# A change to a kernel

A Trainium2 kernel in Tile for eight cores. Each change is traced through the code before it is run; then its result is given, and at the end why.

## The reference

~~~python
import math
import jax, jax.numpy as jnp
from jax import lax
import numpy as np
D_MODEL = 1024
BATCH = 1
SEQ = 1024
DEPTH = 2
N_META = 16
BLOCK_Q = 128
N_A_LAYERS = DEPTH // 2
N_B_LAYERS = DEPTH - N_A_LAYERS
SB_HEADS = 16
SB_HEAD_DIM = D_MODEL // SB_HEADS
DIFF_HEADS = 8
DIFF_QK_DIM = D_MODEL // DIFF_HEADS // 2
DIFF_V_DIM = 2 * DIFF_QK_DIM
ROPE_DIM = DIFF_QK_DIM // 4
ROPE_THETA = 500000.0
D_FF = 4 * D_MODEL
EPS = 1e-6
kernel_name = "yoco_stickbreak_diffattn_hybrid"
def rmsnorm(x, g):
    xf = x.astype(jnp.float32)
    y = xf * lax.rsqrt(jnp.mean(xf * xf, axis=-1, keepdims=True) + EPS)
    return (y * g.astype(jnp.float32)).astype(x.dtype)
def rope_tables(T):
    inv_freq = jnp.power(ROPE_THETA, -jnp.arange(0, ROPE_DIM, 2, dtype=jnp.float32) / ROPE_DIM)
    ang = jnp.arange(T, dtype=jnp.float32)[:, None] * inv_freq[None, :]
    return jnp.cos(ang), jnp.sin(ang)
def apply_partial_rope(x, cos, sin):
    half = ROPE_DIM // 2
    x1 = x[..., :half]
    x2 = x[..., half:ROPE_DIM]
    c = cos[:, None, :]
    s = sin[:, None, :]
    return jnp.concatenate([x1 * c - x2 * s, x2 * c + x1 * s, x[..., ROPE_DIM:]], axis=-1)
def to_blocks(q):
    B, H, T, D = q.shape
    return q.reshape(B, H, T // BLOCK_Q, BLOCK_Q, D).transpose(2, 0, 1, 3, 4)
def from_blocks(o):
    NB, B, H, BQ, D = o.shape
    return o.transpose(1, 2, 0, 3, 4).reshape(B, H, NB * BQ, D)
def merge_heads(o):
    B, H, T, D = o.shape
    return o.transpose(0, 2, 1, 3).reshape(B, T, H * D)
def stick_breaking_attention(q, k, v):
    T = q.shape[2]
    scale = SB_HEAD_DIM ** -0.5
    kf = k.astype(jnp.float32)
    key_pos = jnp.arange(T)
    def one_block(args):
        qb, q0 = args
        z = jnp.einsum('bhqd,bhkd->bhqk', qb.astype(jnp.float32), kf) * scale
        q_pos = q0 + jnp.arange(BLOCK_Q)
        past = key_pos[None, :] < q_pos[:, None]
        log_keep = jnp.where(past, jax.nn.log_sigmoid(-z), 0.0)
        after = lax.cumsum(log_keep, axis=3, reverse=True) - log_keep
        w = jnp.where(past, jnp.exp(jax.nn.log_sigmoid(z) + after), 0.0)
        return jnp.einsum('bhqk,bhkd->bhqd', w.astype(v.dtype), v)
    starts = jnp.arange(T // BLOCK_Q) * BLOCK_Q
    return from_blocks(lax.map(one_block, (to_blocks(q), starts)))
def differential_attention(q1, q2, k1, k2, v, lam):
    T = q1.shape[2]
    scale = DIFF_QK_DIM ** -0.5
    k1f = k1.astype(jnp.float32)
    k2f = k2.astype(jnp.float32)
    key_pos = jnp.arange(T)
    def one_block(args):
        q1b, q2b, q0 = args
        q_pos = q0 + jnp.arange(BLOCK_Q)
        causal = key_pos[None, :] <= q_pos[:, None]
        def probs(qb, kk):
            s = jnp.einsum('bhqd,bhkd->bhqk', qb.astype(jnp.float32), kk) * scale
            return jax.nn.softmax(jnp.where(causal, s, -jnp.inf), axis=-1)
        w = probs(q1b, k1f) - lam * probs(q2b, k2f)
        return jnp.einsum('bhqk,bhkd->bhqd', w.astype(v.dtype), v)
    starts = jnp.arange(T // BLOCK_Q) * BLOCK_Q
    return from_blocks(lax.map(one_block, (to_blocks(q1), to_blocks(q2), starts)))
def squared_relu_mlp(x, g, w_in, w_out):
    h = rmsnorm(x, g)
    return jnp.square(jax.nn.relu(h @ w_in)) @ w_out
def setup_float32(seed: int = 0) -> dict:
    key = jax.random.key(0)
    ks = jax.random.split(key, 20)
    nrm = jax.random.normal
    f32 = jnp.float32
    def w(k, shape, fan_in):
        return nrm(k, shape, f32) * fan_in ** -0.5
    def gain(k, shape):
        return 1.0 + 0.05 * nrm(k, shape, f32)
    return {
        "x": nrm(ks[0], (BATCH, SEQ, D_MODEL), f32),
        "meta_tokens": nrm(ks[1], (N_META, D_MODEL), f32),
        "a_norm_g": gain(ks[2], (N_A_LAYERS, D_MODEL)),
        "a_w_qkv": w(ks[3], (N_A_LAYERS, D_MODEL, 3 * D_MODEL), D_MODEL),
        "a_w_o": w(ks[4], (N_A_LAYERS, D_MODEL, D_MODEL), D_MODEL),
        "kv_norm_g": gain(ks[5], (D_MODEL,)),
        "kv_w": w(ks[6], (D_MODEL, DIFF_HEADS * (2 * DIFF_QK_DIM + DIFF_V_DIM)), D_MODEL),
        "kv_k_norm_g": gain(ks[7], (2, DIFF_QK_DIM)),
        "b_norm_g": gain(ks[8], (N_B_LAYERS, D_MODEL)),
        "b_w_q": w(ks[9], (N_B_LAYERS, D_MODEL, DIFF_HEADS * 2 * DIFF_QK_DIM), D_MODEL),
        "b_q_norm_g": gain(ks[10], (N_B_LAYERS, 2, DIFF_QK_DIM)),
        "b_lambda": 0.1 * nrm(ks[11], (N_B_LAYERS, 4, DIFF_QK_DIM), f32),
        "b_subln_g": gain(ks[12], (N_B_LAYERS, DIFF_V_DIM)),
        "b_w_o": w(ks[13], (N_B_LAYERS, DIFF_HEADS * DIFF_V_DIM, D_MODEL), DIFF_HEADS * DIFF_V_DIM),
        "mlp_norm_g": gain(ks[14], (DEPTH, D_MODEL)),
        "mlp_w_in": w(ks[15], (DEPTH, D_MODEL, D_FF), D_MODEL),
        "mlp_w_out": w(ks[16], (DEPTH, D_FF, D_MODEL), D_FF),
    }
def reference_float32(x, meta_tokens, a_norm_g, a_w_qkv, a_w_o, kv_norm_g, kv_w, kv_k_norm_g,
              b_norm_g, b_w_q, b_q_norm_g, b_lambda, b_subln_g, b_w_o,
              mlp_norm_g, mlp_w_in, mlp_w_out):
    B, S, D = x.shape
    L = S + N_META
    pad = (-L) % BLOCK_Q
    meta = jnp.broadcast_to(meta_tokens.astype(x.dtype)[None], (B, N_META, D))
    h = jnp.concatenate([meta, x, jnp.zeros((B, pad, D), x.dtype)], axis=1)
    T = L + pad
    cos, sin = rope_tables(T)
    shared = None
    for layer in range(DEPTH):
        if layer < N_A_LAYERS:
            i = layer
            hn = rmsnorm(h, a_norm_g[i])
            qkv = (hn @ a_w_qkv[i]).reshape(B, T, 3, SB_HEADS, SB_HEAD_DIM)
            q = qkv[:, :, 0].transpose(0, 2, 1, 3)
            k = qkv[:, :, 1].transpose(0, 2, 1, 3)
            v = qkv[:, :, 2].transpose(0, 2, 1, 3)
            o = stick_breaking_attention(q, k, v)
            h = h + merge_heads(o) @ a_w_o[i]
        else:
            j = layer - N_A_LAYERS
            if shared is None:
                kvn = rmsnorm(h, kv_norm_g)
                kv = kvn @ kv_w
                kk = kv[..., :DIFF_HEADS * 2 * DIFF_QK_DIM].reshape(B, T, DIFF_HEADS, 2, DIFF_QK_DIM)
                k1 = apply_partial_rope(rmsnorm(kk[..., 0, :], kv_k_norm_g[0]), cos, sin)
                k2 = apply_partial_rope(rmsnorm(kk[..., 1, :], kv_k_norm_g[1]), cos, sin)
                vv = kv[..., DIFF_HEADS * 2 * DIFF_QK_DIM:].reshape(B, T, DIFF_HEADS, DIFF_V_DIM)
                shared = (k1.transpose(0, 2, 1, 3), k2.transpose(0, 2, 1, 3), vv.transpose(0, 2, 1, 3))
            k1, k2, vv = shared
            lam_init = 0.8 - 0.6 * math.exp(-0.3 * layer)
            lp = b_lambda[j].astype(jnp.float32)
            lam = jnp.exp(jnp.sum(lp[0] * lp[1])) - jnp.exp(jnp.sum(lp[2] * lp[3])) + lam_init
            hn = rmsnorm(h, b_norm_g[j])
            qq = (hn @ b_w_q[j]).reshape(B, T, DIFF_HEADS, 2, DIFF_QK_DIM)
            q1 = apply_partial_rope(rmsnorm(qq[..., 0, :], b_q_norm_g[j, 0]), cos, sin)
            q2 = apply_partial_rope(rmsnorm(qq[..., 1, :], b_q_norm_g[j, 1]), cos, sin)
            o = differential_attention(q1.transpose(0, 2, 1, 3), q2.transpose(0, 2, 1, 3), k1, k2, vv, lam)
            o = rmsnorm(o, b_subln_g[j]) * (1.0 - lam_init)
            h = h + merge_heads(o).astype(h.dtype) @ b_w_o[j]
        h = h + squared_relu_mlp(h, mlp_norm_g[layer], mlp_w_in[layer], mlp_w_out[layer])
    return h[:, N_META:N_META + S]
_drawn_inputs = setup_float32
def setup_float32(seed=0):
    import zlib
    import numpy as np
    out = dict(_drawn_inputs(seed))
    spreads = {}
    factors = {'kv_k_norm_g': 5.485, 'b_norm_g': 6.253, 'b_q_norm_g': 4.932, 'b_subln_g': 3.261}
    for name, (base, spread) in spreads.items():
        noise = np.random.default_rng([zlib.crc32(name.encode()), seed]).standard_normal(out[name].shape)
        drawn = base * np.exp(spread * noise) if base else spread * noise
        out[name] = __import__('jax').numpy.asarray(drawn.astype(out[name].dtype))
    for name, factor in factors.items():
        out[name] = (out[name] * factor).astype(out[name].dtype)
    return out
def setup_inputs():
    return {k: jnp.asarray(v).astype(jnp.bfloat16) for k, v in setup_float32(0).items()}
def reference(**inputs):
    out = reference_float32(**{k: v.astype(jnp.float32) for k, v in inputs.items()})
    return jax.tree.map(lambda v: v.astype(jnp.bfloat16), out)
~~~

## The kernel

This version passes the check below. Parts that the changes do not touch are left out, as marked.

~~~python
import math
from contextlib import ExitStack
import numpy as np
import ml_dtypes
import concourse.bass as bass
from concourse import mybir
D = 1024
NM = 16
LAM_INIT = 0.8 - 0.6 * math.exp(-0.3)
EPS = 1e-6
CORES = ("core_a", "core_b", "hbm")
GROUPS = [list(range(8))]
STARTS = [0, 272, 528, 784]
SIZES = [272, 256, 256, 256]
# ... lines 15 to 60 left out
def kernel(tc, ins, outs):
    nc = tc.nc
    F32, F16, BF = mybir.dt.float32, mybir.dt.float16, mybir.dt.bfloat16
# ... lines 64 to 67 left out
    x = ins["x"]
    f16np, b16np = _consts()
    cf_d = nc.inline_tensor(f16np, name="cf16")
    cb_d = nc.inline_tensor(b16np, name="cb16")
    with ExitStack() as st:
        wp = st.enter_context(tc.sbuf_pool(name="wp", bufs=1))
        sp = st.enter_context(tc.sbuf_pool(name="sp", bufs=2))
        ps = st.enter_context(tc.psum_pool(name="ps", bufs=2))
        ET = mybir.EngineType
        st.enter_context(tc.manual_schedule(engines={ET.PE, ET.Activation, ET.DVE, ET.SP, ET.Pool}))
        cur = ["x"]
        def O(e, d, after=(), pub=None, acq=None, rel=None, flex=None, pre=0.0, post=0.0):
            return dict(e=e, d=d, after=after, pub=pub, acq=acq, rel=rel, flex=flex, pre=pre, post=post)
        def T(fn, ops=(), deps=(), pub=None):
            return dict(fn=fn, ops=list(ops), deps=list(deps), pub=pub)
        def mmt(cols):
            return cols / 1950.0
# ... lines 85 to 88 left out
        def evac(n, after, rel, pub=None):
            return O("X", 0, after=after, rel=rel, pub=pub, flex=(a1t(n), d1(n)))
        eng = ["act"]
        def bank(shape, dt, nm):
            return ps.tile(shape, dt, name=nm + "_" + cur[0], tag="mm", bufs=3)
        def mm_psum():
            return bank([128, 512], F32, "mm")
        nc.scalar.preload_act_table_set("natural_log_exp_and_others")
        cf = wp.tile([128, f16np.shape[1]], F16, name="cf")
        cb = wp.tile([128, b16np.shape[1]], BF, name="cb")
        NF = 7 * 128
        idf, tri, nones, triM, nM0, nM1, rot = (cf[:, 128 * j : 128 * j + 128] for j in range(7))
        cos, sin = cf[:, NF : NF + 1040], cf[:, NF + 1040 : NF + 2080]
        idb, maskA, maskM, maskB, on1024, on128, blk = (cb[:, 128 * j : 128 * j + 128] for j in range(7))
        scr = nc.dram_tensor("scr", [8, 16], F16)
        n_pace = [0]
        def pace(ap):
            nc.sync.dma_start(out=scr[n_pace[0] : n_pace[0] + 1, :], in_=ap)
            n_pace[0] += 1
        def gvec(ap, n, name):
            t = wp.tile([128, n], BF, name=name + "b")
            with nc.allow_non_contiguous_dma("gain"):
                nc.sync.dma_start(out=t[:], in_=ap)
# ... lines 112 to 130 stand in the diff
            nc.sync.dma_start(out=xr[32 * c : 32 * c + 32, :], in_=x[0, bass.ds(pid * 32 + 256 * c, 32), :])
        load_w3(wqkv, 2, ins["a_w_qkv"][0, :, bass.ds(pid * 128 + 2048, 128)])
        nc.sync.dma_start(out=cb[:], in_=cb_d[:, :])
        nc.sync.dma_start(out=mr[:], in_=ins["meta_tokens"][bass.ds(pid * 2, 2), :])
        wo, win, wout = [], [], []
        for l in range(2):
            wo.append(wp.tile([128, D], BF, name="wo%d" % l))
            win.append(wp.tile([128, 8, 512], BF, name="win%d" % l))
            wout.append(wp.tile([128, 4, D], BF, name="wout%d" % l))
        def load_win(l):
            for q in range(4):
                nc.sync.dma_start(
                    out=win[l][:, 2 * q : 2 * q + 2],
                    in_=ins["mlp_w_in"][l, 256 * q : 256 * q + 256].rearrange("(c p) f -> p c f", p=128),
                )
        def load_wout(l):
            for q in range(4):
                nc.sync.dma_start(out=wout[l][:, q], in_=ins["mlp_w_out"][l, 128 * q : 128 * q + 128, :])
        eps_t = wp.tile([128, 1], F32, name="eps_t")
        nc.vector.memset(eps_t[:], EPS)
        ga32 = wp.tile([128, 8], F32, name="ga32")
        ln8_t = wp.tile([128, 1], F32, name="ln8_t")
        nc.vector.memset(ln8_t[:], -math.log(8.0))
        OFF = [0, 34, 66, 98]
        RS = [34, 32, 32, 32]
        hA = wp.tile([128, 8, 130], F32, name="hA")
        yTs = {}
        def hview(c, l):
            o = OFF[c] + (2 if c == 0 and l == 1 else 0)
            return hA[:, :, o : OFF[c] + RS[c]]
# ... lines 161 to 163 left out
        def rstd_rows(rows_ap, n, nm, on_dve):
            ss = sp.tile([128, 1], F32, name="ss" + nm, tag="ss", bufs=4)
            if on_dve:
                junk = sp.tile([128, D], BF, name="junk" + nm, tag="wq")
                nc.vector.scalar_tensor_tensor(junk[:n], rows_ap, 1.0, rows_ap, ALU.mult, ALU.mult, accum_out=ss[:n])
            else:
                junk = sp.tile([128, D], BF, name="junk" + nm, tag="wTB")
                nc.scalar.activation(junk[:n], rows_ap, ACT.Square, accum_out=ss[:n])
            return ss
        def rstd_rows2(ss, n, nm):
            lnv = sp.tile([128, 1], F32, name="lnv" + nm, tag="lnv", bufs=4)
            nc.scalar.activation(lnv[:n], ss[:n], ACT.Ln, bias=eps_t[:n], scale=1.0 / D)
            rs = sp.tile([128, 1], F32, name="rs" + nm, tag="rs0", bufs=4)
            nc.scalar.activation(rs[:n], lnv[:n], ACT.Exp, scale=-0.5)
            return rs
        def stage0():
            cur[0] = "stage0"
            warm = mm_psum()
            for _ in range(10):
# ... lines 183 to 203 stand in the diff
            ss = rstd_rows(xr[:], 128, "o", False)
            rs = rstd_rows2(ss, 128, "o")
            xn = own["xn"] = sp.tile([128, D], F16, name="xno", tag="xn", bufs=2)
            nc.vector.tensor_scalar(xn[:], xr[:], rs[:], None, ALU.mult)
        def own2():
            cur[0] = "own"
            pt = bank([128, 8, 128], F16, "pt")
            for d in range(8):
                nc.tensor.transpose(pt[:, d, :], own["xn"][:, 128 * d : 128 * d + 128], idf)
            gab = ga[:].unsqueeze(2)
            for c in range(1, 4):
                y = sp.tile([128, 8, 32], F16, name="y%d" % c, tag="y%d" % c, bufs=1)
                yT = sp.tile([128, 8, 8, 32], F16, name="yT%d" % c, tag="yT%d" % c, bufs=1)
                with tc.collective(replica_groups=GROUPS, shared_outs=[yT[:]], sems=1, stream="c%d" % c) as cc:
                    nc.vector.tensor_tensor(y[:], pt[:, :, 32 * c : 32 * c + 32], gab.broadcast_to([128, 8, 32]), ALU.mult)
                    (recv,) = cc.sems
                    inc = cc.remote_dma_broadcast_einops(yT[:], y[:], remote_sem=recv, repeat="R p c r -> S p c R r")
                    cc.wait_inc(recv, inc, acquire=[yT[:]])
                yTs[c] = yT[:].rearrange("p c R r -> p c (R r)")
            pace(y[0:1, 0, 0:16])
        def stage0b():
            cur[0] = "stage0b"
            pt = bank([128, 8, 128], BF, "pth")
            pm = bank([128, 8, 2], BF, "ptmh")
            for d in range(8):
                nc.tensor.transpose(pm[:, d, :], mr[:, 128 * d : 128 * d + 128], idb[:2, :2])
                nc.tensor.transpose(pt[:, d, :], xr[:, 128 * d : 128 * d + 128], idb)
            nc.vector.tensor_copy(hA[:, :, 0:2], pm[:])
            nc.vector.tensor_copy(hA[:, :, 2:130], pt[:])
        qT = wp.tile([128, 1040], F16, name="qT")
        kP = wp.tile([128, 2, 1040], F16, name="kP")
        vP = wp.tile([128, 9, 256], F16, name="vP")
        kM = wp.tile([128, 128], F16, name="kM")
        vM = wp.tile([128, 128], F16, name="vM")
        xM = wp.tile([128, 8, 48], F16, name="xM")
        nc.vector.memset(kM[:], 0.0)
# ... lines 240 to 248 stand in the diff
            if c:
                o = KT[t][0] - STARTS[c]
                return yTs[c][:, d, o : o + 128]
            if layer[0] == 0:
                return yTs[0][:, d, KT[t][0] : KT[t][0] + KT[t][1]]
            return yP[0][:, d, KT[t][0] : KT[t][0] + KT[t][1]]
        yP = [None]
        layer = [0]
        def in_order():
            layer[0] = 1
            yP[0] = sp.tile([128, 8, 272], F16, name="yP", tag="yP", bufs=1)
            v = yTs[0].rearrange("p c (R r) -> p c R r", r=34)
            nc.vector.tensor_copy(yP[0][:, :, 0:16].rearrange("p c (R r) -> p c R r", R=8), v[:, :, :, 0:2])
            nc.vector.tensor_copy(yP[0][:, :, 16:272].rearrange("p c (R r) -> p c R r", R=8), v[:, :, :, 2:34])
        def qkvA(c):
            P, n = STARTS[c], SIZES[c]
            L = []
            PS = {}
            def half(j):
                def f():
                    cur[0] = "qkvA_%d" % c
# ... lines 270 to 272 left out
                return T(f, [O('P', mmt(4 * n), ["x%d" % c], acq='mm')])
            def proj(j):
                xT = yTs[c]
                p = PS.pop(j)
                for d in range(4, 8):
                    nc.tensor.matmul(p[:, :n], wqkv[:, j, d], xT[:, d, :], start=False, stop=d == 7)
# ... lines 279 to 281 left out
            def fq():
                cur[0] = "qkvA_%d" % c
                for o, w, src in proj(0):
                    nc.vector.tensor_scalar(dst(qT[:, o : o + w], src), src, 0.125, None, ALU.mult)
            def fk():
                cur[0] = "qkvA_%d" % c
# ... lines 288 to 335 left out
        def a1(i):
# ... lines 337 to 340 left out
            S = ps.tile([128, 512], F32, name="S_" + cur[0], tag="S", bufs=4)
# ... lines 342 to 346 left out
            else:
                lo = max(kp - P, 0)
# ... lines 349 to 370 left out
        def a3(i):
# ... lines 372 to 374 left out
            S, w, lo, s = v["S"], v["w"], v["lo"], v["sp"]
# ... lines 376 to 407 left out
        def a4(i):
# ... lines 409 to 411 left out
            n, w, lo = SIZES[c], v["w"], v["lo"]
# ... lines 413 to 417 left out
            if t == 0:
                nc.tensor.matmul(acc_o[:, :n], vM[:], v["wT"][:, :n], start=False, stop=True, skip_group_check=True)
                oT = sp.tile([128, 272], F16, name="oT", tag="oT", bufs=2)
# ... lines 421 to 483 left out
        def rows(c, l):
# ... lines 485 to 491 left out
        def reduce_scatter(c, h, rsrc, w):
            rdst = sp.tile([128, w], F16, name="rdst%d" % c, tag="rdst%d" % (c if h == 0 else 0), bufs=1)
            with tc.collective(replica_groups=GROUPS, shared_outs=[rdst[:]], shared_ins=[rsrc[:]], sems=1, stream="c%d" % c) as cc:
                (recv,) = cc.sems
                inc = cc.remote_dma_broadcast_einops(
                    rdst[:], rsrc[:], remote_sem=recv, reduce="R p S f -> S p f", op=ALU.add
# ... lines 498 to 500 left out
        def norm_gather(c, l, g, name):
# ... lines 502 to 515 left out
            def n2():
# ... lines 517 to 519 left out
                with tc.collective(replica_groups=GROUPS, shared_outs=[yT[:]], sems=1, stream="c%d" % c) as cc:
# ... lines 521 to 523 left out
                    lnv = sp.tile([128, 34], F32, name="lnr", tag="lnr")
# ... lines 525 to 529 left out
                    inc = cc.remote_dma_broadcast_einops(yT[:], y[:], remote_sem=recv, repeat="R p c r -> S p c R r")
# ... lines 531 to 541 left out
        def out_tiles(c, l, name, cost, mm, first, kk):
# ... lines 543 to 545 left out
            L = []
# ... lines 547 to 549 left out
            def f(g):
                def pre():
                    cur[0] = name
                    P2[g] = mm_psum()
                    mm(P2[g][:, :n], g * per)
                def fn():
                    cur[0] = name
                    h, q = divmod(g * per, dh)
                    if q == 0:
                        rsrcs[c] = sp.tile([128, 8, dh * r], F16, name="rsrc%d" % c, tag="rsrc%d" % (c if h == 0 else 0), bufs=1)
                    if cost < 0.3 or per == 1:
                        p = mm_psum()
                        for b in range(per):
                            mm(p[:, b * n : b * n + n], g * per + b)
                    else:
                        p = P2.pop(g)
                        mm(p[:, n : 2 * n], g * per + 1)
                    dst = rsrcs[c][:].rearrange("p S (c r) -> p c S r", c=dh)[:, q : q + per]
                    src = p[:, : per * n].rearrange("p (c S r) -> p c S r", c=per, S=8)
# ... lines 569 to 574 left out
                return pre, fn
            for g in range(8 // per):
                pre, fn = f(g)
                dep = first if g == 0 else []
                work = mmt(n * kk)
                if cost >= 0.3 and per == 2:
                    L.append(T(pre, [O('P', work, dep, acq='mm')]))
                    ops = [O('P', work), evac(2 * n, [0], 'mm')]
                else:
                    ops = [O('P', per * work, dep, acq='mm'), evac(per * n, [0], 'mm')]
                h, q = divmod(g * per, dh)
                if q + per == dh:
                    ops += rs_ops(2, [1], "rs_" + name + "_h" * (h < nh - 1), 2.95 / nh)
                L.append(T(fn, ops))
            return L
        def proj_o(c, l):
# ... lines 591 to 597 stand in the diff
            hids = {}
            PS = {}
            def fin0(m):
                def fn():
                    cur[0] = "mlp%d_%d" % (l, c)
                    PS[m] = mm_psum()
                    for d in range(4):
                        nc.tensor.matmul(PS[m][:, :n], win[l][:, d, 128 * m : 128 * m + 128], yTs[c][:, d, :], start=d == 0, stop=False)
                return fn
            def fin1(m):
                def fn():
                    cur[0] = "mlp%d_%d" % (l, c)
                    if m == 0:
                        hids[0] = sp.tile([128, 4, 272], F16, name="hid", tag="hid")
                    p = PS.pop(m)
                    for d in range(4, 8):
                        nc.tensor.matmul(p[:, :n], win[l][:, d, 128 * m : 128 * m + 128], yTs[c][:, d, :], start=False, stop=d == 7)
                    rl = sp.tile([128, 272], F16, name="rl", tag="rl", bufs=3)
                    if eng[0] == "act":
                        nc.scalar.activation(rl[:, :n], p[:, :n], ACT.Relu)
                    else:
                        nc.vector.tensor_scalar(rl[:, :n], p[:, :n], 0.0, None, ALU.max)
                    nc.vector.tensor_tensor(hids[0][:, m, :n], rl[:, :n], rl[:, :n], ALU.mult)
# ... lines 621 to 633 stand in the diff
        nc.gpsimd.memset(qB[64:128, 0, :], 0.0)
        nc.gpsimd.memset(qB[0:64, 1, :], 0.0)
        WB = {}
        def normrope(c, j):
            P, n = (16, 256) if c == 0 and j == 2 else (STARTS[c], SIZES[c])
            v = {}
            def f0():
                cur[0] = "qkvB_%d" % c
                v["p"] = mm_psum()
                for d in range(4):
                    rhs = yTs[c][:, d, :] if c or j == 0 else perm(yTs[c][:, d, :])[1]
                    nc.tensor.matmul(v["p"][:, :n], WB["w"][:, j, d], rhs, start=d == 0, stop=False)
            def f1():
                cur[0] = "qkvB_%d" % c
                g2 = gl["q2" if j == 2 else "k2"]
                p = v["p"]
                for d in range(4, 8):
                    rhs = yTs[c][:, d, :] if c or j == 0 else perm(yTs[c][:, d, :])[1]
                    nc.tensor.matmul(p[:, :n], WB["w"][:, j, d], rhs, start=False, stop=d == 7)
                qg = sp.tile([128, 272], F16, name="qg", tag="qg")
                sq = sp.tile([128, 272], BF, name="sq2", tag="sq2")
                if c or j:
                    parts = [(qg[:, :n], sq[:, :n], p[:, :n])]
                else:
                    m, xx = perm(p[:, :n])
                    parts = [
                        tuple(a[:, lo:hi].rearrange("p (R r) -> p R r", R=8) for a in (qg, sq)) + (v_,)
                        for lo, hi, v_ in ((0, 16, m), (16, 272, xx))
                    ]
                for dq, ds_, src in parts:
                    nc.vector.tensor_scalar(dq, src, g2[:], None, ALU.mult)
                    nc.scalar.activation(ds_, src, ACT.Square)
                v["qg"], v["sq"] = qg, sq
            def f2():
                cur[0] = "qkvB_%d" % c
# ... lines 669 to 673 left out
                lnv = sp.tile([128, 272], F32, name="lnq", tag="lnq")
                nc.scalar.activation(lnv[:, :n], pm[:, :n], ACT.Ln, bias=eps_t[:])
                if j == 2:
                    nc.scalar.activation(lnv[:, :n], lnv[:, :n], ACT.Exp, scale=-0.5, bias=ln8_t[:])
                else:
                    nc.scalar.activation(lnv[:, :n], lnv[:, :n], ACT.Exp, scale=-0.5)
                nc.vector.tensor_tensor(qg[:, :n], qg[:, :n], cos[:, P : P + n], ALU.mult)
                t2 = sp.tile([128, 272], F16, name="t2", tag="t2")
                nc.vector.tensor_tensor(t2[:, :n], pr[:, :n], sin[:, P : P + n], ALU.mult)
                t3 = sp.tile([128, 272], F32, name="t3", tag="t3", bufs=1)
                nc.vector.tensor_tensor(t3[:, :n], qg[:, :n], t2[:, :n], ALU.add)
                if j == 2:
                    for s in range(2):
                        h = slice(64 * s, 64 * s + 64)
                        nc.vector.tensor_tensor(qB[h, s, P : P + n], t3[h, :n], lnv[h, :n], ALU.mult)
                else:
                    nc.vector.tensor_tensor(kB[:, P : P + n], t3[:, :n], lnv[:, :n], ALU.mult)
# ... lines 691 to 697 stand in the diff
                    O('A', a1t(n) + 0.09, [1], rel='mm'), O('A', a1t(n) + 0.04 + 0.09 * (j == 2), [2]),
                    O('V', 0.2), O('V', d1(n), [0], rel='mm'), O('V', d1(n), [5]),
                    O('V', d1(n) * (2 if j == 2 else 1), [3, 6], pub="kq%d_%d" % (j, c)),
                ]),
            )
        def qkvB(c):
            P = STARTS[c]
            k0, k1, k2 = normrope(c, 0)
            q0, q1, q2 = normrope(c, 2)
            def fv(t):
                def fn():
                    cur[0] = "qkvB_%d" % c
                    kp, kn = KT[t]
                    pv = mm_psum()
                    for d in range(8):
                        nc.tensor.matmul(pv[:kn, :128], vcols(c, d, t), WB["w"][:, 1, d], start=d == 0, stop=d == 7)
                    nc.vector.tensor_copy(vB[:kn, t, :], pv[:kn, :128])
                return T(fn, [O('P', mmt(1024), ["yPb"] if c == 0 else [], acq='mm'), O('V', 0.2, [0], pub="vB%d" % t, rel='mm')])
            vs = [fv(t) for t in CT[c]]
            return [k0, k1, q0, q1, k2] + ([T(in_order, [O('V', 0.75, pub="yPb")])] if c == 0 else []) + vs[:1] + [q2] + vs[1:]
        nlam = wp.tile([128, 1], F32, name="nlam")
        gsl = wp.tile([128, 1], F32, name="gsl")
        def attnB(c):
            P, n = STARTS[c], SIZES[c]
            V = {0: {}, 1: {}}
            box = {}
            def b1(u):
                def fn():
                    cur[0] = "attnB_%d" % c
                    v = V[u]
# ... lines 728 to 732 left out
                    while hi > 0:
                        lo = max(0, hi - 512)
                        pieces.append((lo, hi))
                        hi = lo
                    Ssb = sp.tile([128, 2, 1040], F32, name="Ssb", tag="Ssb", bufs=2)
                    mx = sp.tile([128, 2, 4], F32, name="mx", tag="mx")
                    for ip, (lo, hi) in enumerate(pieces):
                        w = hi - lo
                        for s in range(2):
                            S = ps.tile([128, 512], F32, name="S_" + cur[0], tag="S", bufs=4)
# ... lines 743 to 750 left out
                    pt = sp.tile([128, 2, 1040], F16, name="pt16", tag="pt16")
                    ds = sp.tile([128, 2], F32, name="ds", tag="ds")
# ... lines 753 to 759 left out
                while hi > 0:
                    lo = max(0, hi - 512)
# ... lines 762 to 769 left out
            def b3(u):
                def fn():
                    v = V[u]
                    pt, ds, nk = v["pt"], v["ds"], v["nk"]
# ... lines 774 to 777 left out
                    wq = sp.tile([128, 1040], F16, name="wq", tag="wq")
                    nc.vector.tensor_tensor(wq[:, :nk], pt[:, 0, :nk], pt[:, 1, :nk], ALU.add)
                    dg = sp.tile([128, 128], F16, name="dg", tag="dg")
# ... lines 781 to 783 left out
            def b4(u):
                t = 2 * c + u
                L = []
                def grp(js):
                    def fn():
                        cur[0] = "attnB_%d" % c
                        v = V[u]
                        wq, dg = v["wq"], v["dg"]
# ... lines 792 to 836 left out
            def b7():
# ... lines 838 to 841 left out
                lnv = sp.tile([128, 256], F32, name="lno", tag="lnq")
                nc.scalar.activation(lnv[:], pm[:, :256], ACT.Ln, bias=eps_t[:])
                nc.scalar.activation(lnv[:], lnv[:], ACT.Exp, scale=-0.5)
                oT = sp.tile([128, 272], F16, name="oT", tag="oT", bufs=2)
                nc.vector.scalar_tensor_tensor(oT[:, :256], acc_o[:, :256], gsl[:], lnv[:], ALU.mult, ALU.mult)
                oTs[c] = oT
            return [b1(0), b1(1), b3(0)] + b4(0) + [b3(1), b5(0)] + b4(1) + [b5(1), T(b6, [O('A', a1t(256), ["ob%d1" % c], pub="sqo%d" % c)]), T(b7, [
                O('P', mmt(256), ["sqo%d" % c], acq='mm'), O('A', a1t(256) + 0.09, [0], rel='mm'), O('A', a1t(256) + 0.04, [1]),
                O('V', 0.4, [2], rel='acc', pub="oT1_%d" % c),
            ])]
        def finish(c):
# ... lines 853 to 855 left out
            L = []
            def part(h):
                v = {}
                def n1():
                    rdst = rd.pop((c, h))
                    hb = v["hb"] = sp.tile([128, dh, 32], BF, name="hb", tag="hb", bufs=2)
                    nc.vector.tensor_tensor(hb[:], hview(c, 1)[:, dh * h : dh * h + dh], rdst[:].rearrange("p (c r) -> p c r", c=dh), ALU.add)
                def fn():
                    cur[0] = "finish_%d" % c
                    hb = v["hb"]
                    fd = sp.tile([32 * na, 8, 256], BF, name="fd", tag="yT%d" % (c if h == 0 else 0), bufs=1)
                    with tc.collective(replica_groups=GROUPS, shared_outs=[fd[:]], sems=1, stream="c%d" % (c if h == 0 else 0)) as cc:
                        pt = bank([32 * na, 2, 128], BF, "ptf")
                        for a in range(na):
                            for b in range(2):
                                nc.tensor.transpose(pt[32 * a : 32 * a + 32, b, :], hb[:, 2 * a + b, :], idb)
                        fin = sp.tile([32 * na, 256], BF, name="fin", tag="finr", bufs=2)
                        nc.vector.tensor_copy(fin[:], pt[:].rearrange("p c f -> p (c f)"))
                        (recv,) = cc.sems
                        inc = cc.remote_dma_broadcast_einops(fd[:], fin[:], remote_sem=recv, repeat="R p f -> S p R f")
                        cc.wait_inc(recv, inc, acquire=[fd[:]])
                    for a in range(na):
                        f0 = 512 * h + 256 * a
                        dst = out[0, 256 * c : 256 * c + 256, f0 : f0 + 256].rearrange("(R r) f -> r R f", R=8)
                        nc.sync.dma_start(out=dst, in_=fd[32 * a : 32 * a + 32])
                k = "%d%d" % (c, h)
                return [
                    T(n1, [O('V', d1(256 // nh), ["rs_mlp1_%d" % c + "_h" * (h < nh - 1)], pub="hb" + k)], ["fin%d0" % (c - 1)] if c else []),
                    T(fn, [O('P', 0.9 / nh, ["hb" + k], acq='mm'), O('V', 0.25, [0], rel='mm')]
                      + [O('G', 0.1, [1]), O('D', 1.5 / nh, [2], pre=0.4, post=0.35), O('D', 1.6 / nh, [3], pre=1.4, post=1.5, pub="fin" + k)]),
                ]
            for h in range(nh):
                L += part(h)
# ... lines 889 to 900 stand in the diff
            gl["q2"] = gvec(ins["b_q_norm_g"][0].rearrange("s (d o) -> (s d) o", o=1), 1, "gq2")
            gl["sub"] = gvec(ins["b_subln_g"][0].rearrange("(d o) -> d o", o=1), 1, "gsub")
# ... lines 903 to 914 stand in the diff
                nc.vector.tensor_tensor(w[:, j], w[:, j].bitcast(BF), g[:].unsqueeze(2).broadcast_to([128, 8, 128]), ALU.mult)
            return T(fn, [O("V", 1.14, ["wkvl"], pub="wkv" if j == 2 else None)])
        def loads2():
            load_win(1)
            load_wout(1)
        def lam():
            lpr = wp.tile([128, 2, 64], F32, name="lpr")
            l4 = gl["lam"][:].rearrange("p (a b) d -> p a b d", b=2)
            nc.vector.tensor_tensor(lpr[:], l4[:, :, 0, :], l4[:, :, 1, :], ALU.mult)
            lsm = wp.tile([128, 2], F32, name="lsm")
            nc.vector.tensor_reduce(lsm[:], lpr[:], axis=AX.X, op=ALU.add)
            lex = wp.tile([128, 2], F32, name="lex")
            nc.scalar.activation(lex[:], lsm[:], ACT.Exp)
            nc.vector.tensor_tensor(nlam[:], lex[:, 1:2], lex[:, 0:1], ALU.subtract)
            nc.vector.tensor_scalar(nlam[:], nlam[:], -LAM_INIT, None, ALU.add)
            nc.vector.tensor_scalar(gsl[:], gl["sub"][:], 1.0 - LAM_INIT, None, ALU.mult)
        streams = []
        def add(prio, L, deps=(), pub=None):
            L[0]["deps"] = L[0]["deps"] + list(deps)
            if pub is not None:
                L[-1]["pub"] = pub
            streams.append((prio, L))
        stage0()
        for c in range(4):
            add(10 + c if c else 7, qkvA(c), ["qkvA%d" % (c - 1)] if c else [], pub="qkvA%d" % c)
        add(8, [a_iter(i) for i in range(-3, NI + 1)])
        add(9.5, [T(stage0b, [O('P', 1.2, acq='mm'), O('P', 0.2, acq='mm'), O('V', 0.1, [1], rel='mm'), O('V', 1.13, [0], rel='mm')], pub="h")], ["own"])
        add(9, [
            T(own1, [O('A', 1.05, ["xr"]), O('A', 0.2, [0]), O('A', 0.12, [1]), O('V', 0.4, [2], pub="xno")]),
# ... lines 944 to 955 stand in the diff
            add(60 + c, qkvB(c), ["qkvB%d" % (c - 1)] * (c > 0), pub="qkvB" + k)
            add(25, attnB(c), ["qkvB%d" % c] + ["aB%d" % (c - 1)] * (c > 0))
            add(6, proj_o(c, 1))
            add(5, norm_gather(c, 1, lambda: gm[1][:], "c" + k))
            add(80 + c, mlp(c, 1), ["rs_mlp1_%d" % (c - 1)] * (c > 0))
# ... lines 961 to 971 stand in the diff
            pos = [0] * len(streams)
            done = set()
            order = []
            def sim(th):
                if any(d not in done for d in th["deps"]):
                    return None
                c2, t2, res, idle = {}, {}, [], 0.0
                g2, f2 = {}, {}
                start0 = None
                ch = None
                for o in th["ops"]:
                    ready = 0.0
                    for a in o["after"]:
# ... lines 985 to 993 left out
                        ready = max(ready, tm + (0.0 if e == "D" or e == oe == "P" else 0.13 if e == oe else LAT))
                    e, d = o["e"], o["d"]
                    if e == "X":
                        fa = max(ready, c2.get("A", clk["A"])) + o["flex"][0]
                        fv = max(ready, c2.get("V", clk["V"])) + o["flex"][1]
                        e, d = ("A", o["flex"][0]) if fa <= fv else ("V", o["flex"][1])
                        ch = "act" if e == "A" else "dve"
                    p = o["acq"]
# ... lines 1002 to 1057 left out
~~~

## The check

Each version is built for the chip and then run in the instruction-level simulator with its race detector on. The run must end, and the outputs must be finite and agree with the reference within bounds. A version can fail by a data race, a semaphore race, a deadlock, NaN or inf, wrong values, a read of memory that it has not written, or a refusal by the build. The simulator fills memory that was never written with NaN and refuses most reads of bytes that still belong to an earlier tile. Tile gives a tile its slot at its first write; tiles of one tag take their slots in the order in which the code first writes them, while other ready work may be reordered; a deadlock over slots is found when the kernel is built.

## Change 1, to the kernel above

~~~diff
--- before.py
+++ after.py
@@ -112,19 +112,19 @@
             return t
         def load_w3(dst, j, ap):
             nc.sync.dma_start(out=dst[:, j], in_=ap.rearrange("(c p) f -> p c f", p=128))
-        nc.scalar.dma_start(out=cf[:, 0:NF], in_=cf_d[:, 0:NF])
         x0 = sp.tile([128, 2, D], BF, name="x0", tag="Ssb")
         mrow = sp.tile([16, D], BF, name="mrow", tag="Ssb")
         for t in range(2):
             nc.sync.dma_start(out=x0[:, t], in_=x[0, 128 * t : 128 * t + 128, :])
         nc.sync.dma_start(out=mrow[:], in_=ins["meta_tokens"][:, :])
+        nc.sync.dma_start(out=cf[:, 0:NF], in_=cf_d[:, 0:NF])
         pid = nc.sync.partition_id()
         xr = wp.tile([128, D], BF, name="xr")
         mr = wp.tile([2, D], BF, name="mr")
         wqkv = wp.tile([128, 3, 8, 128], BF, name="wqkv", tag="wqkv")
         ga = wp.tile([128, 8], BF, name="gab")
         with nc.allow_non_contiguous_dma("gain"):
-            nc.scalar.dma_start(out=ga[:], in_=ins["a_norm_g"][0].rearrange("(c p) -> p c", p=128))
+            nc.sync.dma_start(out=ga[:], in_=ins["a_norm_g"][0].rearrange("(c p) -> p c", p=128))
         load_w3(wqkv, 0, ins["a_w_qkv"][0, :, bass.ds(pid * 128, 128)])
         load_w3(wqkv, 1, ins["a_w_qkv"][0, :, bass.ds(pid * 128 + 1024, 128)])
         for c in range(4):
@@ -183,21 +183,38 @@
                 nc.tensor.matmul(warm[:], kM[:], vP[:].rearrange("p t f -> p (t f)")[:, 0:512], start=True, stop=True)
             xT = sp.tile([128, 8, 272], F16, name="xT0", tag="yT0", bufs=1)
             rows = [(x0[:, 0], 128, 16), (x0[:, 1], 128, 144), (mrow[:], 16, 0)]
-            ss = [rstd_rows(ap, n, "r%d" % j, j == 1) for j, (ap, n, o) in enumerate(rows)]
+            ss = sp.tile([128, 3], F32, name="ss3", tag="ss3", bufs=1)
+            nc.gpsimd.memset(ss[:], 1.0)
+            for j, (ap, n, o) in enumerate(rows):
+                junk = sp.tile([128, D], BF, name="junk%d" % j, tag="wq" if j == 1 else "wTB")
+                if j == 1:
+                    nc.vector.scalar_tensor_tensor(junk[:n], ap, 1.0, ap, ALU.mult, ALU.mult, accum_out=ss[:n, j : j + 1])
+                else:
+                    nc.scalar.activation(junk[:n], ap, ACT.Square, accum_out=ss[:n, j : j + 1])
+            nc.vector.tensor_copy(ga32[:], ga[:])
+            lnv = sp.tile([128, 3], F32, name="lnv3", tag="lnv3", bufs=1)
+            nc.scalar.activation(lnv[:], ss[:], ACT.Ln, bias=eps_t[:], scale=1.0 / D)
+            rs = sp.tile([128, 3], F32, name="rs3", tag="rs3", bufs=1)
+            nc.scalar.activation(rs[:], lnv[:], ACT.Exp, scale=-0.5)
             gab = ga[:].unsqueeze(2)
-            pts = []
-            for j in (0, 2, 1):
-                ap, n, o = rows[j]
-                rs = rstd_rows2(ss[j], n, "r%d" % j)
-                xn = sp.tile([128, D], F16, name="xn%d" % j, tag="xn", bufs=2)
-                nc.vector.tensor_scalar(xn[:n], ap, rs[:n], None, ALU.mult)
-                pt = bank([128, 8, 128], F16, "pt%d" % j)
-                for d in range(8):
-                    nc.tensor.transpose(pt[:, d, :n], xn[:n, 128 * d : 128 * d + 128], idf[:n, :n])
-                lo = 3 if j == 1 else 0
-                nc.vector.tensor_tensor(xT[:, lo:, o : o + n], pt[:, lo:, :n], gab[:, lo:].broadcast_to([128, 8 - lo, n]), ALU.mult)
-                for d in range(lo):
-                    nc.scalar.activation(xT[:, d, o : o + n], pt[:, d, :n], ACT.Copy, scale=ga32[:, d : d + 1])
+            for j, (ap, n, o) in enumerate(rows):
+                dg = sp.tile([128, 128], F16, name="dgx%d" % j, tag="dgx", bufs=3)
+                nc.vector.tensor_scalar(dg[:n, :n], idf[:n, :n], rs[:n, j : j + 1], None, ALU.mult)
+                for h in range(2):
+                    if j == 2:
+                        pt = bank([128, 4, 128], F32, "ptx")
+                    else:
+                        pt = ps.tile([128, 4, 128], F32, name="ptx_" + cur[0], tag="S", bufs=4)
+                    for d in range(4):
+                        e = 4 * h + d
+                        nc.tensor.matmul(pt[:, d, :n], ap[:, 128 * e : 128 * e + 128], dg[:n, :n], start=True, stop=True, skip_group_check=True)
+                    if j == 0 and h == 1:
+                        for d in range(4):
+                            nc.scalar.activation(xT[:, 4 + d, o : o + n], pt[:, d, :n], ACT.Copy, scale=ga32[:, 4 + d : 5 + d])
+                    else:
+                        nc.vector.tensor_tensor(
+                            xT[:, 4 * h : 4 * h + 4, o : o + n], pt[:, :, :n], gab[:, 4 * h : 4 * h + 4].broadcast_to([128, 4, n]), ALU.mult
+                        )
             yTs[0] = xT[:]
         own = {}
         def own1():
@@ -240,9 +257,8 @@
         nc.vector.memset(vP[:], 0.0)
         nc.vector.memset(kP[64:128, 0, :], 0.0)
         nc.vector.memset(kP[0:64, 1, :], 0.0)
-        nc.vector.tensor_copy(ga32[:], ga[:])
-        nc.vector.memset(vM[:], 0.0)
-        nc.vector.memset(xM[:], 0.0)
+        nc.gpsimd.memset(vM[:], 0.0)
+        nc.gpsimd.memset(xM[:], 0.0)
         KT = [(0, 16)] + [(16 + 128 * i, 128) for i in range(8)]
         CT = [[0, 1, 2], [3, 4], [5, 6], [7, 8]]
         def vcols(c, d, t):
@@ -591,7 +607,7 @@
             n = 8 * rows(c, l)
             def mm(p, d):
                 nc.tensor.matmul(p, wo[l][:, 128 * d : 128 * d + 128], oTs[c][:, :n], start=True, stop=True)
-            return out_tiles(c, l, "proj%d_%d" % (l, c), 0.135, mm, ["oT%d_%d" % (l, c), "wo%d" % l], 1)
+            return out_tiles(c, l, "proj%d_%d" % (l, c), 0.135, mm, ["oT%d_%d" % (l, c), ("ld0", "ld6")[l]], 1)
         def mlp(c, l):
             n = 8 * rows(c, l)
             L = []
@@ -621,13 +637,13 @@
                 return fn
             for m in range(4):
                 L += [
-                    T(fin0(m), [O('P', mmt(4 * n), ["y" + "ac"[l] + str(c), "win%d" % l], acq='mm')]),
+                    T(fin0(m), [O('P', mmt(4 * n), ["y" + "ac"[l] + str(c), ("ld0", "ld6")[l]], acq='mm')]),
                     T(fin1(m), [O('P', mmt(4 * n)), evac(n, [0], 'mm'), O('V', 0.2, [1], pub="hid%d_%d" % (l, c) if m == 3 else None)]),
                 ]
             def mm(p, d):
                 for m in range(4):
                     nc.tensor.matmul(p, wout[l][:, m, 128 * d : 128 * d + 128], hids[0][:, m, :n], start=m == 0, stop=m == 3)
-            return L + out_tiles(c, l, "mlp%d_%d" % (l, c), 0.54, mm, ["hid%d_%d" % (l, c), "wout%d" % l], 4)
+            return L + out_tiles(c, l, "mlp%d_%d" % (l, c), 0.54, mm, ["hid%d_%d" % (l, c), ("ld1", "ld7")[l]], 4)
         kB = wp.tile([128, 1040], F16, name="kB")
         vB = wp.tile([128, 9, 128], F16, name="vB")
         qB = wp.tile([128, 2, 1040], F16, name="qB")
@@ -691,7 +707,7 @@
             k = "%d_%d" % (j, c)
             x2 = 0.07 if c == 0 and j == 0 else 0.0
             return (
-                T(f0, [O('P', mmt(4 * n), ["yb%d" % c, "wkv"], acq='mm')]),
+                T(f0, [O('P', mmt(4 * n), ["yb%d" % c, "wkv", "ld2", "ld3"], acq='mm')]),
                 T(f1, [O('P', mmt(4 * n)), O('V', d1(n) + 0.06 + x2, [0], pub="qg" + k), O('A', a1t(n) + x2, [1], pub="sq" + k, rel='mm')]),
                 T(f2, [
                     O('P', mmt(n), ["qg" + k], acq='mm'), O('P', mmt(n), ["sq" + k], acq='mm'),
@@ -889,12 +905,18 @@
             return L
         gm = [None, None]
         gl = {}
-        def loads0():
+        def loads_a():
             nc.sync.dma_start(out=wo[0][:], in_=ins["a_w_o"][0])
             gm[0] = gvec(ins["mlp_norm_g"][0].rearrange("(c p) -> p c", p=128), 8, "gm0")
             load_win(0)
+        def loads_b():
+            pace(kP[0:1, 0, 272:288])
             load_wout(0)
+        def loads_c():
+            pace_h(0)
             nc.sync.dma_start(out=cf[:, NF:], in_=cf_d[:, NF:])
+        def loads_d():
+            pace(kP[0:1, 0, 784:800])
             gl["kv"] = gvec(ins["kv_norm_g"].rearrange("(c p) -> p c", p=128), 8, "gkv")
             gl["b"] = gvec(ins["b_norm_g"][0].rearrange("(c p) -> p c", p=128), 8, "gb")
             gl["k2"] = gvec(ins["kv_k_norm_g"].rearrange("s (d o) -> (s d) o", o=1), 1, "gk2")
@@ -903,12 +925,22 @@
             gm[1] = gvec(ins["mlp_norm_g"][1].rearrange("(c p) -> p c", p=128), 8, "gm1")
             gl["lam"] = wp.tile([128, 4, 64], BF, name="lamt")
             nc.sync.dma_start(out=gl["lam"][:], in_=ins["b_lambda"][0:1].broadcast_to([128, 4, 64]))
-        def loads1():
-            w = WB["w"] = wp.tile([128, 3, 8, 128], F16, name="wkv")
-            load_w3(w.bitcast(BF) if 0 else w[:].bitcast(BF), 0, ins["kv_w"][:, bass.ds(pid * 128, 128)])
-            load_w3(w[:].bitcast(BF), 1, ins["kv_w"][:, bass.ds(pid * 128 + 1024, 128)])
-            load_w3(w[:].bitcast(BF), 2, ins["b_w_q"][0])
+        def pace_h(c):
+            pace(hA[0:1, 0, OFF[c] : OFF[c] + 8].bitcast(F16))
+        def loads_e():
+            WB["w"] = wp.tile([128, 3, 8, 128], F16, name="wkv")
+            w = WB["w"][:].bitcast(BF)
+            pace_h(1)
+            for j in range(2):
+                load_w3(w, j, ins["kv_w"][:, bass.ds(pid * 128 + 1024 * j, 128)])
+            load_w3(w, 2, ins["b_w_q"][0])
+        def loads_f():
+            pace_h(2)
             nc.sync.dma_start(out=wo[1][:], in_=ins["b_w_o"][0])
+            load_win(1)
+        def loads_g():
+            pace_h(0)
+            load_wout(1)
         def fold(j):
             def fn():
                 w, g = WB["w"], gl["b" if j == 2 else "kv"]
@@ -944,12 +976,20 @@
             T(own2, [O('P', 0.8, ["xno"], acq='mm'), O('V', 0.34, [0])] + ag_ops(2, [1], "x1") + [O('V', 0.34)] + ag_ops(5, [4], "x2")
               + [O('V', 0.34, rel='mm')] + ag_ops(8, [7], "x3"), pub="own"),
         ])
-        add(0, [T(loads0), T(loads1), T(loads2, pub="l2")], ["own"])
-        add(1, [fold(0), fold(1), fold(2)], ["rs_proj0_1", "l2"])
-        add(1, [T(lam, [O('V', 0.5)], pub="lam")], ["oT0_3", "l2"])
+        add(8.5, [
+            T(loads_a, [O('D', 4.4, ["x3"], pre=2.2, post=0.8, pub="ld0")]),
+            T(loads_b, [O('D', 3.2, ["k1"], pre=2.2, post=0.8, pub="ld1")]),
+            T(loads_d, [O('D', 2.2, ["k3"], pre=2.2, post=0.8, pub="ld3")]),
+            T(loads_c, [O('D', 1.65, ["sqa0"], pre=2.2, post=0.8, pub="ld2")]),
+            T(loads_e, [O('D', 4.4, ["sqa1"], pre=2.2, post=0.8, pub="wkvl")]),
+            T(loads_f, [O('D', 4.0, ["sqa2"], pre=2.2, post=0.8, pub="ld6")]),
+            T(loads_g, [O('D', 3.2, ["sqb0"], pre=2.2, post=0.8, pub="ld7")]),
+        ])
+        add(1, [fold(0), fold(1), fold(2)], ["wkvl"])
+        add(1, [T(lam, [O('V', 0.5)], pub="lam")], ["oT0_3", "ld3"])
         for c in range(4):
             k = "%d" % c
-            add(6, proj_o(c, 0), ["l2"])
+            add(6, proj_o(c, 0))
             add(5, norm_gather(c, 0, lambda: gm[0][:], "a" + k))
             add(50 + c, mlp(c, 0), ["rs_mlp0_%d" % (c - 1)] * (c > 0))
             add(5, norm_gather(c, 0, None, "b" + k))
@@ -961,11 +1001,9 @@
             add(6.5, finish(c))
         LAT = 0.16
         BUFS = {"mm": 3, "S": 4, "acc": 1}
-        X0 = {"x0": (7.8, "D"), "xr": (7.4, "D")}
-        X0.update({"wo0": (18.0, "D"), "win0": (23.0, "D"), "wout0": (26.0, "D"), "wkvl": (33.0, "D")})
-        X0.update({"wo1": (34.0, "D"), "win1": (38.0, "D"), "wout1": (41.0, "D")})
+        X0 = {"x0": (8.2, "D"), "xr": (8.6, "D")}
         def plan():
-            clk = {"P": 7.8, "A": 7.8, "V": 7.8, "G": 5.0, "D": 9.5}
+            clk = {"P": 8.0, "A": 7.8, "V": 8.2, "G": 5.0, "D": 10.5}
             tags = dict(X0)
             got = {p: 0 for p in BUFS}
             freed = {p: [] for p in BUFS}
~~~

### Trace

1. Hunks in order.
- H1: the load of `cf[:, 0:NF]` and the load of `ga` move from the scalar queue to the sync queue.
- H2: `stage0` is rewritten. New tiles `ss3`, `lnv3`, `rs3` [128,3] F32, `dgx` [128,128] F16 bufs 3; PSUM `ptx` [128,4,128] F32 in tags "S" and "mm"; transposes become matmuls against a diagonal; the `ga32` copy moves in.
- H3: memsets of `vM`, `xM` go to GpSimd; the old `ga32` copy is removed.
- H4, H5, H6: planner names "wo", "win", "wout" become "ld0", "ld1", "ld6", "ld7"; `f0` gains "ld2", "ld3".
- H7, H8: `loads0`, `loads1` and the loads of `loads2` split into `loads_a` to `loads_g`, with `pace` reads of `kP` and `hA` into DRAM `scr` [8,16].
- H9: new load stream at priority 8.5; deps of `fold`, `lam`, `proj_o` change.
- H10: planner clocks and `X0`.

2. H1. `cf` is F16 from `cf_d`, `ga` BF from a BF input: no cast, so the sync queue is legal. First readers of `idf` and `ga` are in `stage0`, traced after both DMAs. Tile draws those edges.

3. H2, `ss`. Is any byte read unwritten? `nc.gpsimd.memset(ss[:], 1.0)` covers [128,3]. j=0 writes column 0 on 128 partitions, j=1 column 1, j=2 column 2 on partitions 0..15. Partitions 16..127 of column 2 keep 1.0; Ln(1/1024+eps) is finite. Does the accumulator output add onto the 1.0? The Trainium skill, page "VectorE: DVE Perf Modes", describes the accumulator output as a separate read with its own destination, so an overwrite. Even an add would shift a sum near 1024 by 0.1%. `junk` tags: j=0 and j=2 use "wTB", j=1 "wq"; they have no readers, so slots free at once.

4. H2, the diagonal. `dg[:n,:n] = idf * rs[:n, j]` is diag(rs_j). Matmul gives out[m,k] = sum_p ap[p,128e+m]·dg[p,k] = ap[k,128e+m]·rs[k]: the normalised transpose. j=0: e=0..7, columns 16..143; j=1: 144..271; j=2: n=16, lhsT [16,128], rhs [16,16], columns 0..15. All 8 × 272 columns of `xT` are written: j=0,h=1 by four ScalarE copies with `ga32[:, 4+d]`, the others by `tensor_tensor` with `gab[:, 4h:4h+4]`. Feature 128e+m takes gain `ga[m,e]`, matching "(c p) -> p c". rs near 1 in F16 rounds by 5e-4. Operand types: BF stationary, F16 moving. The printed `fin0` multiplies BF `win` by F16 `yTs`, and `wo` BF by F16 `oTs`, the same pairing, neither fp32.

5. H2, PSUM bits. `pt` is 4·128·4 = 2048 bytes, one bank. Four matmuls with `start=True` on disjoint columns: each clears the bank's bits and overwrites its own columns; the skill's PSUM page states that only bits are cleared and data stays. Nothing accumulates. For j=2 only `pt[:, :, :16]` is written and only that is read. Each `pt` is read by one engine only (ScalarE for j=0,h=1, VectorE otherwise).

6. Slots. Tag "S", bufs 4: four tiles (j=0,1 × h=0,1), 2048 bytes, equal to the size of `S` [128,512] F32. Tag "mm", bufs 3: `warm`, then two `ptx` for j=2: three tiles. Banks remain 3+4+1. Later "S" and "mm" tiles wait for readers that depend only on `stage0` work, traced before any stream. `dgx`: three tiles, three slots. No cycle. SBUF growth is under 1 KiB per partition.

7. `ga32`. Written in `stage0` before its only printed reader, the ScalarE copy. H3: `vM`, `xM` are SBUF, legal for GpSimd; later writers get Tile's write-after-write edges. The removed copy carried no wait another instruction needs.

8. `scr` rows. `pace` calls: `own2` 1, `loads_b`, `loads_c`, `loads_d`, `loads_e`, `loads_f`, `loads_g` 1 each: 7 rows, indices 0..6 of 8. Each row is written once. Shapes: `kP[0:1,0,272:288]` is [1,16] F16; `hA[0:1,0,OFF:OFF+8]` F32 bitcast is [1,16] F16. All match `scr[i:i+1,:]`, no cast.

9. Are the paced bytes written? `kP[0:64,0,:]` is not memset; the memsets cover `kP[64:128,0]` and `kP[0:64,1]`. Columns 272..287 are chunk 1, 784..799 chunk 3, written by `fk`. The ops wait on "k1" and "k3". The lines that publish these names (288 to 335) are left out. `hA` columns 0..7, 34..41, 66..73: `stage0b` writes 0:2 and 2:130 whole; "sqa0" comes from `norm_gather`, after the residual update. Those lines are left out as well. If the DMA read precedes a later update of `hA`, Tile adds a write-after-read edge; edges that follow trace order cannot close a cycle among themselves.

10. Trace order of the loads, stream order a, b, d, c, e, f, g. How `sim` treats an unpublished name in `after` is left out (985 to 993); `f0` already relied on "wkv" that way, since `WB["w"]` must exist first.
- `wo[0]`, `win[0]`, `gm[0]`: `loads_a` publishes "ld0"; `proj_o(c,0)` and `fin0` wait on it. `gm[0]` is used in `norm_gather` after `proj_o`, so it exists.
- `wout[0]`: "ld1", waited on in `out_tiles`.
- `cos`, `sin`: "ld2"; `gl["k2"]`, `gl["q2"]`: "ld3"; both in `f0`, ahead of `f1`, `f2`.
- `gm[1]`, `gl["sub"]`, `gl["lam"]`: in `loads_d`, before e.
- `wo[1]`, `win[1]`: "ld6"; `wout[1]`: "ld7". `loads2` is now unused.

11. Planner deadlock? `add(..., ["wkvl"])` and `["oT0_3","ld3"]` are task deps tested against `done`, yet "wkvl" and "ld3" are op names. The passing code used "rs_proj0_1", an op name from `rs_ops`, and "oT0_3" as task deps, so op names reach `done`. Chains: d needs "k3" from `qkvA(3)`, independent of loads. c needs "sqa0": `proj_o(0,0)` needs only "ld0". e needs "sqa1", f "sqa2": from `proj_o(1,0)`, `proj_o(2,0)`. g needs "sqb0": `mlp(0,0)` needs "ld0", "ld1". No need points backward. `fold` reads `gl["kv"]`, set in d before e.

12. Runtime order on the sync queue. A `pace` blocks later sync DMAs until its source is written. Those producers are traced earlier and need only earlier loads, so the queue advances. `nlam`, `gsl` are written by `lam`, which now waits for "ld3" at priority 1, well before `attnB`; its link to `attnB` is in lines left out. The removed dep "l2" guarded only the existence of loads, now covered by the new names; "rs_proj0_1" only held the folds back in the plan. In-place `fold` on `wkv` follows the DMAs by Tile's edges.

13. Weighing. No certain fault appears in the printed lines. The riskiest new access is `pace(kP[0:1, 0, 272:288])` and its chunk-3 twin on bytes with no memset, closed by the "k1" and "k3" waits in `T(loads_b, ...)` and `T(loads_d, ...)`. Next are the four `start=True` matmuls (step 5) and unseen planner names. The forecast is a pass.

Verdict before the run: it passes the check (chance of passing: 70 in 100).

### Result

The version produced NaN or inf.

~~~text
concourse.bass_interp.WorkerFailure: Worker process crashed during simulation: 5 (exit code 1)
Worker 5 raised bass_rust.NonfiniteError: hA_141 has 1 nonfinite elements, 6.25%
~~~

## Trying a fix

The message names `hA_141`: one nonfinite element, 6.25 %, on worker 5, so the read has 16 elements. `hA` is F32; only `pace_h`, which the change adds, reads 16: `hA[0:1, 0, OFF[c] : OFF[c] + 8].bitcast(F16)` makes two halves of each of eight words. The message reports a nonfinite element, not a read of unwritten memory. A residual sum has arbitrary low mantissa bits; a low half whose bits 10 to 14 are all ones is an F16 Inf or NaN, about 1 in 32. High halves of ordinary F32 values escape this. A repair must copy these words as F32. `scr` stays F16 for `y` and `kP`, which are genuine F16, so `pace_h` gets an F32 DRAM tensor; its one definition mends `loads_c`, `loads_e`, `loads_f` and `loads_g`.

~~~diff
--- before.py
+++ after.py
@@ -926,6 +926,8 @@
             gl["lam"] = wp.tile([128, 4, 64], BF, name="lamt")
             nc.sync.dma_start(out=gl["lam"][:], in_=ins["b_lambda"][0:1].broadcast_to([128, 4, 64]))
+        hscr = nc.dram_tensor("hscr", [8, 8], F32)
         def pace_h(c):
-            pace(hA[0:1, 0, OFF[c] : OFF[c] + 8].bitcast(F16))
+            nc.sync.dma_start(out=hscr[n_pace[0] : n_pace[0] + 1, :], in_=hA[0:1, 0, OFF[c] : OFF[c] + 8])
+            n_pace[0] += 1
         def loads_e():
             WB["w"] = wp.tile([128, 3, 8, 128], F16, name="wkv")
~~~

The DMA now reads eight finite F32 words and writes eight F32 words, the same 32 bytes on the same queue, without a cast. The shared counter stays within indices 0 to 6, so every row of `hscr` is written at most once and fits in 8. No SBUF is added, and the order and waits are unchanged. The main remaining risk is a later fault that the stop hid, such as a race around the re-timed loads; that is judged less likely than a pass. Chance of passing: 85 in 100.

The patched version passed the check.

The run confirms that the copy passes without the F16 view, though not on a chip. The patch only quiets the check: the same 32 bytes move at the same place in the order, and nothing is given up. The patched run reads the same words as F32 and passes, which rules out an unwritten read. "A repair must copy these words as F32" is too strong: an integer view of the same bytes holds no Inf or NaN either. "Only" `pace_h` and the residual's low bits rest partly on left-out lines.

## Why change 1 failed

The rule, borne out by the message and the passing run, is that the simulator tests an operand for finiteness in the dtype of its view, a DMA source included. Before the change the printed call of `pace` read `y`, a true F16 tile, and no printed line read `hA` as F16. On a chip (not run) the DMA copies bytes unchanged into `scr`, which no printed line reads, so only the checker objects.

The trace in hindsight. Step 8 stood on the faulty line and closed it on its shape and the absence of a cast: "`hA[0:1,0,OFF:OFF+8]` F32 bitcast is [1,16] F16. All match `scr[i:i+1,:]`, no cast." Step 9 asked whether the bytes were written and how the read is ordered, not what they hold. The printed `hA = wp.tile([128, 8, 130], F32, name="hA")`, with step 9's own remark that the read follows the residual update, was the clue to ask what the halves would read as. Step 13 then ranked the `kP` reads as riskiest, left the `bitcast` out of the weighing, and wrongly forecast a pass.

The count of 7 rows in step 8 is right, and the patched version relies on it for `hscr`. Step 3 cited the VectorE page for an overwrite by the accumulator output; that page covers only j=1, not the two ScalarE writes. Step 4 had the pairing right: BF stationary and F16 moving, as in `fin0`, and the build accepted it.

To carry over. When a change reads data through a view in another float type, here a `bitcast` of F32 to F16, even for a dummy pacing DMA, check whether the bits can read as Inf or NaN in that type. A matching shape and the absence of a cast do not close that check.
